# A change to a kernel

A Trainium2 kernel in raw Bass. Each change is traced through the code before it is run; then its result is given, and at the end why.

## The inputs

From the reference program:

~~~python
D_MODEL = 1024
BATCH = 1
SEQ = 1024
DEPTH = 2
GRID_W = 64
CTX_LEN = 256
N_MIXERS = 2
D_RNN = 1024
RG_HEADS = 8
RG_BLOCK = D_RNN // RG_HEADS
RG_CONV = 4
RG_C = 8.0
POOL_WINDOWS = (2, 4, 8, 16)
N_POOL_GROUPS = len(POOL_WINDOWS)
POOL_GROUP = D_MODEL // N_POOL_GROUPS
D_FF = 3 * D_MODEL
FFN_CONV = 3
N_MOD = 6
N_RG_LAYERS = (DEPTH + 1) // 2
N_POOL_LAYERS = DEPTH // 2
EPS = 1e-6
kernel_name = "hybrid_rglru_pool_dit_trunk"
_drawn_inputs = setup_inputs
def setup_inputs(seed: int = 0) -> dict:
    key = jax.random.key(seed)
    ks = iter(jax.random.split(key, 32))
    f32 = jnp.float32
    def nrm(shape, scale):
        return jax.random.normal(next(ks), shape, f32) * scale
    a0 = jax.random.uniform(next(ks), (N_RG_LAYERS, 2, D_RNN), f32, 0.9, 0.999)
    return {
        "x": nrm((BATCH, SEQ, D_MODEL), 1.0),
        "c": nrm((BATCH, D_MODEL), 1.0),
        "ctx": nrm((BATCH, CTX_LEN, D_MODEL), 1.0),
        "c_ctx": nrm((D_MODEL,), 1.0),
        "ada_w": nrm((DEPTH, D_MODEL, N_MOD * D_MODEL), 0.5 * D_MODEL ** -0.5),
        "ada_b": nrm((DEPTH, N_MOD * D_MODEL), 0.01),
        "norm_pre_mix": 1.0 + nrm((DEPTH, D_MODEL), 0.05),
        "norm_post_mix": 1.0 + nrm((DEPTH, D_MODEL), 0.05),
        "norm_pre_ffn": 1.0 + nrm((DEPTH, D_MODEL), 0.05),
        "norm_post_ffn": 1.0 + nrm((DEPTH, D_MODEL), 0.05),
        "rg_w_in": nrm((N_RG_LAYERS, D_MODEL, 2 * D_RNN), D_MODEL ** -0.5),
        "rg_conv_w": nrm((N_RG_LAYERS, RG_CONV, D_RNN), RG_CONV ** -0.5),
        "rg_conv_b": nrm((N_RG_LAYERS, D_RNN), 0.01),
        "rg_gate_a_w": nrm((N_RG_LAYERS, 2, RG_HEADS, RG_BLOCK, RG_BLOCK), RG_BLOCK ** -0.5),
        "rg_gate_a_b": nrm((N_RG_LAYERS, 2, D_RNN), 0.01),
        "rg_gate_x_w": nrm((N_RG_LAYERS, 2, RG_HEADS, RG_BLOCK, RG_BLOCK), RG_BLOCK ** -0.5),
        "rg_gate_x_b": nrm((N_RG_LAYERS, 2, D_RNN), 0.01),
        "rg_lambda": jnp.log(a0) - jnp.log1p(-a0),
        "rg_w_out": nrm((N_RG_LAYERS, D_RNN, D_MODEL), D_RNN ** -0.5),
        "pool_w": nrm((N_POOL_LAYERS, N_POOL_GROUPS, POOL_GROUP, POOL_GROUP), POOL_GROUP ** -0.5),
        "pool_b": nrm((N_POOL_LAYERS, D_MODEL), 0.01),
        "pool_scale": 1.0 + nrm((N_POOL_LAYERS, D_MODEL), 0.1),
        "ffn_w_up": nrm((DEPTH, D_MODEL, 2 * D_FF), D_MODEL ** -0.5),
        "ffn_conv_w": nrm((DEPTH, FFN_CONV, D_FF), FFN_CONV ** -0.5),
        "ffn_conv_b": nrm((DEPTH, D_FF), 0.01),
        "ffn_w_down": nrm((DEPTH, D_FF, D_MODEL), D_FF ** -0.5),
    }
def setup_inputs(seed=0):
    import zlib
    import numpy as np
    out = dict(_drawn_inputs(seed))
    spreads = {}
    factors = {'ctx': 4.244,
     'norm_post_mix': 2.679,
     'norm_post_ffn': 2.917,
     'rg_conv_b': 6.093,
     'rg_gate_a_b': 39.289,
     'rg_gate_x_b': 23.543,
     'pool_b': 8.0,
     'ffn_conv_b': 8.0}
    for name, (base, spread) in spreads.items():
        noise = np.random.default_rng([zlib.crc32(name.encode()), seed]).standard_normal(out[name].shape)
        drawn = base * np.exp(spread * noise) if base else spread * noise
        out[name] = __import__('jax').numpy.asarray(drawn.astype(out[name].dtype))
    for name, factor in factors.items():
        out[name] = (out[name] * factor).astype(out[name].dtype)
    return out
~~~

## The kernel

This version passes the check below. Parts that the changes do not touch are left out, as marked.

~~~python
from contextlib import ExitStack
import concourse.bass as bass
from concourse import mybir
P = 128
D = 1024
T = 1024
NC_ = 256
KT = D // P
HF = 512
NH = 8
FJ = 3 * D // P
GW = 64
# ... lines 13 to 26 left out
BAND_AT = [0]
# ... lines 28 to 30 left out
ADA0 = 16
# ... lines 32 to 34 left out
LINE = 512
FR = LINE / 1024
# ... lines 37 to 40 left out
def build_trunk(nc, xT, ctxT, params, ada, wA, wB, wC, gatew, poolw, poolcnt, ident_in, outT):
    with ExitStack() as top:
        def sb(name, shape, dt=F32, scope=top):
            return scope.enter_context(nc.sbuf_tensor(name, shape, dt))
        def sem(name):
            return top.enter_context(nc.semaphore(name))
        def overlay(*plan):
            with ExitStack() as scope:
                out = []
                for n, item in enumerate(plan):
                    if isinstance(item, tuple):
                        out.append(sb(*item, scope=scope))
                    else:
                        sb(f"gap_{plan[-1][0]}_{n}", [P, int(item * 256)], scope=scope)
            return out
        M = sb("M", [P, LINE // 4 - 32])
        WC_lo, F_lo, F_lo_last = overlay(
            ("WC_lo", [P, D], F32R), ("F_lo", [P, T], F32R), ("F_lo_last", [P, T], F32R))
# ... lines 59 to 65 stand in the diff
        silu_c = sb("silu_c", [P, KT, 2])
        cA = sb("cA", [P, 4, KT])
        cG = sb("cG", [P, 4, KT])
        pbs = sb("pbs", [P, KT])
        dM = sb("dM", [P, 4])
        ident = sb("ident", [P, P])
        ones = sb("ones", [P, P])
        eps = sb("eps", [P, 1])
        rms = sb("rms", [P, KT])
        rstd = sb("rstd", [P, KT])
        rms_c = sb("rms_c", [P, 2])
        rstd_c = sb("rstd_c", [P, 2])
# ... lines 78 to 85 stand in the diff
            ("IB0", [P, TA]), ("IB1", [P, TA]), ("TH0", [P, TA]), ("TH1", [P, TA]), ("gw", [P, 4, P]))
# ... lines 87 to 93 stand in the diff
        T2_raw, = overlay(72, ("T2_raw", [P, KT // 2, HF]))
        T3_raw, = overlay(88, ("T3_raw", [P, KT // 2, HF]))
        T1_raw, = overlay(104, ("T1_raw", [P, KT // 2, HF]))
        Ub, V, F_hi, t1, U2, So_hi, So_lo, E = overlay(
            112, ("Ub", [P, T + 2]), FR - 1 / 32, ("V", [P, T]), ("F_hi", [P, T], F32R), ("t1", [P, HF]), ("U2", [P, HF]),
            ("So_hi", [P, 3 * HF], F32R), ("So_lo", [P, 3 * HF], F32R), ("E", [P, KT, P]))
        So_raw, = overlay(134 + FR, ("So_raw", [P, 3 * HF]))
# ... lines 101 to 111 left out
        OPS = {"11": (W_hi["A"], W_lo["A"], 0), "12": (W_hi["A"], W_lo["A"], HF),
# ... lines 113 to 128 left out
        def ready_at(name, t, first=False):
# ... lines 130 to 142 left out
        OUT = {"11": 2, "12": 3, "S4": 6, "S1": 7, "S2": 2, "S3": 3, "22": 2}
# ... lines 144 to 146 left out
        pool_w, spare = overlay(128 + FR, ("pool_w", [P, 2, D]), ("spare", [P, 2 * D], F32R))
        cc, cnt_row = overlay(145 + FR, ("cc", [P, 3, len(WINDOWS) * KT]), ("cnt_row", [P, P]))
        cnt3, = overlay(120 + FR, ("cnt3", [P, T]))
        cnt = (raw["C"][:], cnt1[:], Ub[:, 0:T], cnt3[:])
        ps = top.enter_context(nc.psum_tensor("ps", [P, 8, 512], F32))
        AB01, AB23, AB45, AB67 = (ps[:, b:b + 2, :] for b in (0, 2, 4, 6))
# ... lines 153 to 159 stand in the diff
        w_ready = {s: sem(f"w_ready_{s}") for s in "ABC"}
        made, op_hi, op_ready, op_done = sem("combined"), sem("op_hi"), sem("op_ready"), sem("op_done")
        t_raw, t_hi, t_lo, t4_lo = sem("t_raw"), sem("t_hi"), sem("t_lo"), sem("t4_lo")
# ... lines 163 to 165 left out
        unit_done = {s: sem(f"unit_done_{s}") for s in "AB"}
        extra_done = sem("extra_done")
# ... lines 168 to 174 stand in the diff
        sq_made, sum_even, sum_odd = ([sem(f"{n}{h}") for h in range(2)] for n in ("sq_made", "sum_even", "sum_odd"))
        sum_both, sum_last = ([sem(f"{n}{h}") for h in range(2)] for n in ("sum_both", "sum_last"))
# ... lines 177 to 185 stand in the diff
        extra_full, extra_hi, extra_ready, out0_done = sem("extra_full"), sem("extra_hi"), sem("extra_ready"), sem("out0_done")
        y_scaled, y_evac = sem("y_scaled"), sem("y_evac")
# ... lines 188 to 205 left out
        def col(name, n=0, w=1):
            c = _COLS[name] + n
            return par[:, bass.ds(c, w)]
# ... lines 209 to 239 left out
        def adds_to(q, h, chain, pairs, tree=0):
# ... lines 241 to 253 left out
        def both_to(q, h):
            return trees_to(q, h)
# ... lines 256 to 261 stand in the diff
                return (sq4[:, p % 4] if q == 4 else sq6[:, p]), 0
            if q % 2 == 0 and q:
                return (acc + tuple(S))[p % 4], p // 4 * HF
            return acc[p] if p < 2 else S[p % 2], h * HF
        def square_cols(q, h, p):
            src, at = square_slot(q, h, p)
            return src[:, at:at + HF]
        def ssq_bank(q, h):
            return 2 if q in (3, 7) else 6 + h if q == 4 else 4 + h
        def rb_bank(q, h):
# ... lines 272 to 277 stand in the diff
            eng.wait_ge(x_new[m % 2], 8 * i + 4 * h + m // 2 + 1)
        @block.sync
        def _(sp_):
            def load_raw(s, n):
                if not (isinstance(n, int) and n == 0):
                    sp_.wait_ge(w_ready[s], n)
                if s != "C" and isinstance(n, int) and n >= NH + REPEATED:
                    n -= REPEATED
                sp_.dma_start(raw[s][:], {"A": wA, "B": wB, "C": wC}[s][n]).then_inc(raw_full[s], 16)
# ... lines 287 to 291 left out
            def load_unit(e):
                if isinstance(e, int) and e < 4:
                    sp_.wait_ge(red_made, 4 * NH + (0, 0, 2, 1)[e])
                else:
                    sp_.wait_ge(red_made, 4 * NH + e - 2)
                    if isinstance(e, int) and e == 4:
# ... lines 298 to 330 stand in the diff
                if not last:
                    sp_.wait_ge(gate_done, 4 * hd + 4)
                    sp_.dma_start(gw[:], gatew[hd + 1]).then_inc(gw_full, 16)
                load_raw("B", hd + 2)
# ... lines 335 to 340 left out
            def load_extra(L):
# ... lines 342 to 345 left out
                sp_.dma_start(raw["C"][:], wA[N_STD - REPEATED + FJ * L + 1]).then_inc(extra_full, 16)
# ... lines 347 to 444 left out
        def _(pe):
            def product(s, w_cols, pieces, first=True, last=True):
                for w, part in ((W_hi[s], 0), (W_hi[s], 1), (W_lo[s], 0)):
                    for out, hi, lo in pieces:
                        mm = pe.matmul(out, w[:, w_cols:w_cols + P], (hi, lo)[part],
                                       start=first and w is W_hi[s] and part == 0,
                                       stop=last and w is W_lo[s])
                return mm
            def piece(banks, hi, lo, k, h):
                return banks[:, h], hi[:, k, hs(h)], lo[:, k, hs(h)]
            def ada_direct(out):
                pe.wait_ge(e_full, 32)
                pe.wait_ge(e1_full, 32)
                for i, tile in enumerate((E, E_first)):
                    for k in range(KT):
                        mm = pe.matmul(out[:, i:i + 1], tile[:, k], silu_c[:, k, 0:1], start=k == 0, stop=k == KT - 1)
                mm.then_inc(ada_out, 1)
            def unit(s, n, banks):
                pe.wait_ge(w_ready[s], n + 1)
# ... lines 464 to 487 stand in the diff
                    mm = pe.matmul(out[:, i:i + 1], red[:, i], ones[:, 0:1], start=True, stop=True)
                mm.then_inc(ada_out, 1)
            def column_sums(q, h, src, at, first, last):
                for t in range(4):
                    mm = pe.matmul(ps[:, ssq_bank(q, h), 4 * h + t:4 * h + t + 1], src[:, at + t * P:at + t * P + P],
                                   ones[:, 0:1], start=first and t == 0, stop=last and t == 3)
                if last:
                    mm.then_inc(ssq_done[h], 1)
            def square_sums(q, h):
                last, total = square_slot(q, h, KT - 1), square_slot(q, h, 0)
                kind = form(q, h)
                if kind == "chain":
                    end = chain_end(q, h)
                    if q % 2 == 0:
                        for p in range(end, KT):
                            pe.wait_ge(sq_made[h], 8 * q + p + 1)
                            column_sums(q, h, *square_slot(q, h, p), p == end, False)
                    pe.wait_ge(sum_even[h], evens_to(q + 1, h))
                    column_sums(q, h, *total, q == 1 or end == KT, q != 1 or end == KT)
                    if q == 1 and end < KT:
                        pe.wait_ge(sq_made[h], 8 * q + KT)
                        column_sums(q, h, *last, False, True)
                elif kind == "late":
                    for n in range(4):
                        if n < 2:
                            pe.wait_ge((sum_even, sum_odd)[n][h], (evens_to, odds_to)[n](q + 1, h))
                        else:
                            pe.wait_ge(sq_made[h], 8 * q + n + 5)
                        column_sums(q, h, *square_slot(q, h, n if n < 2 else n + 4), n == 0, n == 3)
                elif kind == "pool":
                    pe.wait_ge(sum_odd[h], odds_to(q + 1, h))
                    column_sums(q, h, *total, True, True)
                elif kind == "tree":
                    pe.wait_ge(sum_last[h], trees_to(q + 1, h))
                    column_sums(q, h, *total, True, True)
                else:
                    pe.wait_ge(acc_copied, 1)
                    column_sums(q, h, *total, True, True)
            def add_squares(q, h, ps_):
                for p in ps_:
                    pe.wait_ge(sq_made[h], 8 * q + p + 1)
                    pe.matmul(ps[:, 5], ident[:], square_cols(q, h, p), start=p == 0, stop=p == KT - 1)\
                        .then_inc(acc_done, 1)
            def spread(q, h):
                pe.wait_ge(rstd_made[h], q + 1)
                for t in range(4):
                    mm = pe.matmul(ps[:, rb_bank(q, h), t * P:t * P + P],
                                   rstd[:, 4 * h + t:4 * h + t + 1].to_broadcast([P, P]), ident[:],
                                   start=True, stop=True)
                mm.then_inc(rb_done[h], 1)
# ... lines 538 to 575 stand in the diff
                    ada_columns(4 * hd, 4, ps[:, 3, 0:4])
                    pe.wait_ge(g_made, hd)
                    unit("B", hd, AB67)
                pe.wait_ge(gw_full, 16 * hd + 16)
                pe.wait_ge(u_made, hd + 1)
                for gi in range(4):
                    if gi == 0:
                        pe.wait_ge(rec_evac, hd + 1)
                    elif gi == 1:
                        pe.wait_ge(ada_added, hd + 1)
# ... lines 586 to 588 left out
                    for out, src in ((ps[:, b, 0:NC_], u[:, 0:NC_]), (ps[:, b + 1], u[:, LAT:LAT + HF]),
                                     (ps[:, b + 2], u[:, LAT + HF:TA])):
                        mm = pe.matmul(out, gw[:, gi], src, start=True, stop=True)
                    mm.then_inc(gate_done, 1)
                if not last:
# ... lines 594 to 596 left out
                    for k in range(KT):
                        pieces = [piece(ps[:, 1:3, :], H_hi, H_lo, k, h) for h in range(2)]
# ... lines 599 to 607 stand in the diff
            head(NH - 1, last=True)
            def wait_gated(h, k):
# ... lines 610 to 613 left out
            for m in range(KT):
# ... lines 615 to 622 left out
                for k in range(KT - 1):
                    if m == 0:
                        wait_gated(0, k)
                    mm = product(s, k * P, [piece(ps[:, m:m + 1], H_hi, H_lo, k, 0)], k == 0, False)
# ... lines 627 to 632 left out
            for m in range(KT):
# ... lines 634 to 636 left out
                for k in range(KT):
# ... lines 638 to 650 left out
                    mm = product(s, k * P, [(ps[:, m % 4], H_hi[:, k, hs(1)], H_lo[:, k, hs(1)])],
# ... lines 652 to 827 left out
            def window_sums(n):
# ... lines 829 to 847 left out
                for i in tiles:
# ... lines 849 to 851 left out
                    for z in (ZT_hi, ZT_lo):
                        split = z is ZT_hi and r0 < covered < r1
                        for a0, a1 in ((r0, covered), (covered, r1)) if split else ((r0, r1),):
                            at = BAND_AT[g] + (a0 - (2 * i - w // 2 + 1)) * GW
                            mm = pe.matmul(out[:, (a0 - 8 * h) * GW:(a1 - 8 * h) * GW], z[:, i, mt * P:mt * P + P],
# ... lines 857 to 861 left out
                for i in own:
                    less_count(ZT_hi, i, start=False, stop=False)
                    mm = less_count(ZT_lo, i, start=False, stop=i == own[-1])
# ... lines 865 to 881 left out
        def _(act):
            A = act.activation
            def round_hi(s, n):
                act.wait_ge(raw_full[s], 16 * n + 16)
                if not (isinstance(n, int) and n == 0):
                    act.wait_ge(unit_done[s], n)
                A(W_hi[s][:], raw[s][:], ACT.Copy).then_inc(w_hi[s], 1)
# ... lines 889 to 894 left out
            def round_op(name, L, j):
                t = step_at(L, j)
                dst, _, at = OPS[name]
# ... lines 898 to 900 left out
                else:
# ... lines 902 to 904 left out
                    if name == "S3":
                        act.wait_ge(made, made_at("S3", t))
# ... lines 907 to 910 left out
                A(dst[:, at:at + HF], src[:, src_at:src_at + HF], ACT.Copy).then_inc(op_hi, 1)
            def square(q, h, p, src, scale=1.0, bias=0.0):
                if q in (1, 2):
                    if h == 1 and p == 0:
                        act.wait_ge(ssq_done[0], q + 1)
                elif q in (4, 6):
                    if h == 1 and p == 0:
                        act.wait_ge(ssq_done[1], q)
# ... lines 919 to 926 stand in the diff
                    act.wait_ge((sum_even, sum_odd)[p % 2][h], (evens_to, odds_to)[p % 2](q, h) + p // 2 - 1)
                A(square_cols(q, h, p), src, ACT.Square, scale=scale, bias=bias).then_inc(sq_made[h], 1)
            def norm_root(q, h):
                act.wait_ge(ssq_done[h], q + 1)
                A(rms[:, 4 * h:4 * h + 4], ps[:, ssq_bank(q, h), 4 * h:4 * h + 4], ACT.Sqrt, scale=1.0 / D,
                  bias=eps[:, 0:1]).then_inc(rms_made[h], 1)
            def fill_h(i, L, ffn_part, h, ks=range(KT)):
                for k in ks:
                    act.wait_ge(x_scaled, 16 * i + 8 * h + k + 1)
                    c = 48 * L + 24 * ffn_part + k
                    if k % 2 == 0:
                        A(H_hi[:, k, hs(h)], Y[:, k, hs(h)], ACT.Identity, bias=M[:, c:c + 1]).then_inc(h_hi, 1)
                    else:
                        A(Y[:, k, hs(h)], Y[:, k, hs(h)], ACT.Identity, bias=M[:, c:c + 1]).then_inc(affine_made, 1)
                        act.wait_ge(affine_made, AFFINE_BASE[i] + 4 * h + k // 2 + 1)
                        A(H_hi[:, k, hs(h)], Y[:, k, hs(h)], ACT.Copy).then_inc(h_hi, 1)
            act.wait_ge(par_full, 16)
            A(silu_c[:], col("cond", 0, 16).rearrange("p (k v) -> p k v", v=2), ACT.Silu).then_inc(silu_done, 1)
            A(sp[:, 0], col("lam", 0, 16), ACT.Abs).then_inc(softplus_step, 1)
            act.wait_ge(softplus_step, 1)
# ... lines 947 to 972 stand in the diff
                A(H_hi[:, k, hs(h)], Y[:, k, hs(h)], ACT.Copy).then_inc(h_hi, 1)
            def head(hd, last=False):
# ... lines 975 to 979 left out
                A(rec[:, 2 + LAT:2 + TA], flat(ps[:, 1:3, :]), ACT.Copy).then_inc(rec_evac, 1)
# ... lines 981 to 988 left out
                if last:
                    act.wait_ge(unit_done["B"], hd + 1)
# ... lines 991 to 1264 left out
        def _(pool):
            TT = pool.tensor_tensor
            def lo_of_unit(s, n):
                pool.wait_ge(w_hi[s], n + 1)
                TT(W_lo[s][:], raw[s][:], W_hi[s][:].bitcast(F32), ALU.subtract).then_inc(w_ready[s], 1)
# ... lines 1270 to 1272 left out
            def lo_of_odd(i, h, ks=range(1, KT, 2)):
                for k in ks:
                    pool.wait_ge(h_hi, H_BASE[FILL[i]] + 8 * h + k + 1)
                    TT(H_lo[:, k, hs(h)], Y[:, k, hs(h)], H_hi[:, k, hs(h)].bitcast(F32), ALU.subtract)\
                        .then_inc(h_ready[1], 1)
            def odd_sum(q, h, p):
# ... lines 1279 to 1281 left out
                to = square_cols(q, h, 1)
# ... lines 1283 to 1302 left out
            def combine(name, L, j):
# ... lines 1304 to 1312 left out
                else:
                    pool.wait_ge(made, made_at(before, t))
                if name != "S3" and not (isinstance(t, int) and t == 1):
                    pool.wait_ge(op_done, done_at(name, t - 1))
                TT(dst, a, b, op).then_inc(made, 1)
            def fill_ffn(L, h):
                if h == 1 - L:
                    pool.wait_ge(ssq_done[1], 2)
# ... lines 1321 to 1323 left out
            pool.memset(ones[:], 1.0).then_inc(memset_done, 1)
            pool.memset(eps[:], EPS).then_inc(memset_done, 1)
            pool.memset(s_exp[:], 0.0).then_inc(memset_done, 1)
            def first_sums(h):
                for p in range(1, KT):
                    pool.wait_ge(sq_made[h], p + 1)
                    if p > 1:
# ... lines 1331 to 1351 stand in the diff
                ms = pool.memset(t, 0.0)
            ms.then_inc(zeros_ready, 1)
            def gated_lo(h, k):
                pool.wait_ge(h_hi, gated_at(h, k))
                TT(H_lo[:, k, hs(h)], Y[:, k, hs(h)], H_hi[:, k, hs(h)].bitcast(F32), ALU.subtract)\
                    .then_inc(gated_pool, 1)
            def head(hd, last=False):
# ... lines 1359 to 1365 left out
                for d in range(1 if last else 2):
                    pool.wait_ge(gate_evac, 4 * hd + 2 * d + 2)
                    TT(IB[d][:], IB[d][:], u[:], ALU.mult).then_inc(iu_made, 1)
# ... lines 1369 to 1400 left out
            def lo_of_op(name, L, j):
                t = step_at(L, j)
                hi, lo, at = OPS[name]
# ... lines 1404 to 1520 left out
        def _(dve):
            TT, STT, TS = dve.tensor_tensor, dve.scalar_tensor_tensor, dve.tensor_scalar
# ... lines 1523 to 1581 left out
            def coefs(i, L, ffn_part):
                a, o = 48 * L + 24 * ffn_part, 8 * L
                STT(cA[:, i], M[:, a + 8:a + 16], 1.0,
                    col(("npre_mix", "npre_ffn")[ffn_part], o, 8), ALU.add, ALU.mult)
# ... lines 1586 to 1591 left out
            def scale_tiles(i, q, h, src, fill=True, ks=range(KT)):
                dve.wait_ge(rb_done[h], q + 1)
                for k in ks:
                    STT(Y[:, k, hs(h)], src[:, k, hs(h)], cA[:, i, k:k + 1], ps[:, rb_bank(q, h)],
                        ALU.mult, ALU.mult).then_inc(x_scaled, 1)
                    if fill and k % 2:
                        e = k - 1
                        c = {0: 0, 1: 24, 3: 72}[i] + e
                        dve.wait_ge(h_hi, H_BASE[FILL[i]] + 8 * h + e + 1)
                        STT(H_lo[:, e, hs(h)], Y[:, e, hs(h)], M[:, c:c + 1], H_hi[:, e, hs(h)].bitcast(F32),
                            ALU.add, ALU.subtract).then_inc(h_ready[0], 1)
# ... lines 1603 to 1625 left out
            dve.reciprocal(sp[:, 6], sp[:, 4]).then_inc(softplus_step, 1)
            TT(sp[:, 3], sp[:, 3], sp[:, 1], ALU.mult).then_inc(softplus_step, 1)
            dve.wait_ge(softplus_step, 10)
            TT(sp[:, 3], sp[:, 3], sp[:, 6], ALU.mult).then_inc(softplus_step, 1)
            TS(sp[:, 7], col("lam", 0, 16), -1.0, 0.0, ALU.mult, ALU.max).then_inc(softplus_step, 1)
            dve.wait_ge(softplus_step, 12)
            TT(sp[:, 3], sp[:, 3], sp[:, 7], ALU.add).then_inc(softplus_step, 1)
            dve.wait_ge(softplus_step, 13)
            dve.wait_ge(memset_done, 3)
# ... lines 1635 to 1685 stand in the diff
                    dve.wait_ge(conv_step, 3 * hd + tap)
                    STT(u[:], rec[:, tap:tap + TA], col("rg_conv_w", tap * NH + hd), u[:], ALU.mult, ALU.add)\
                        .then_inc(conv_step if tap < 3 else u_made, 1)
            def scans(hd, d, iu=iu_made):
                n = 2 * hd + d + 1
                dve.wait_ge(sqrt_made, n)
                STT(TH[d][:], RA[d][:], 1.0, TH[d][:], ALU.add, ALU.mult).then_inc(mult_made, 1)
                dve.wait_ge(mult_made, n)
                dve.wait_ge(iu, n if iu is iu_made else 1)
                TT(IB[d][:], IB[d][:], TH[d][:], ALU.mult).then_inc(b_made, 1)
# ... lines 1696 to 1698 left out
                dve.tensor_tensor_scan(h[0], a[0], b[0], 0.0, ALU.mult, ALU.add).then_inc(scan_ctx, 1)
# ... lines 1700 to 2027 left out
    ada = np.concatenate([out_tiles(a["ada_w"][i]) for i in range(2)])
# ... lines 2029 to 2044 left out
~~~

## The check

Each version is built for the chip and then run in the instruction-level simulator with its race detector on. The run must end, and the outputs must be finite and agree with the reference within bounds. A version can fail by a data race, a semaphore race, a deadlock, NaN or inf, wrong values, a read of memory that it has not written, or a refusal by the build. The simulator fills memory that was never written with NaN and refuses most reads of bytes that still belong to an earlier tile. The race detector takes semaphore waits and drains, with what follows from them, as order. Queue order serves between TensorE's matmuls and transposes, except in the row-tile case below; on another engine it does not order a compute instruction's write after an earlier compute instruction's read, whatever the distance. It also counts as data races, when nothing orders them, two engines on one PSUM bank and 32-partition quadrant, reads included; two matmuls from different row tiles of one tiling mode into one bank and quadrant; and two Pool instructions in which different Q7 cores both read or both write the same 16 partitions, the cores being counted from each operand's start partition. A wait on an engine's compute instruction covers its earlier compute instructions. Most reads of SBUF or PSUM bytes last written under another tensor's name are refused, padding included.

## Change 1, to the kernel above

~~~diff
--- before.py
+++ after.py
@@ -59,7 +59,9 @@
         rawC, S1, rawA = sb("rawC", [P, D]), sb("S1", [P, T]), sb("rawA", [P, D])
         Y = sb("Y", [P, KT, T])
         raw = {"A": rawA, "B": sb("rawB", [P, D]), "C": rawC}
-        W_hi = {s: sb(f"W{s}_hi", [P, D], F32R) for s in "ABC"}
+        W_hi = {s: sb(f"W{s}_hi", [P, D], F32R) for s in "AB"}
+        W_hi["C"], = overlay(("WC_hi", [P, D], F32R))
+        sq0 = sb("sq0", [P, T])
         W_lo = {"A": sb("WA_lo", [P, D], F32R), "B": sb("WB_lo", [P, D], F32R), "C": WC_lo}
         S = [sb("S0", [P, T]), S1]
         par = sb("par", [P, NPAR])
@@ -78,8 +80,8 @@
         s_tanh = sb("s_tanh", [P, 2 * NH])
         s_exp = sb("s_exp", [P, 2 * NH])
         H_hi, H_lo = overlay(("H_hi", [P, KT, T], F32R), ("H_lo", [P, KT, T], F32R))
-        ada_first, ctx_x, ctx_sq, diag_c = overlay(
-            ("ada_first", [P, ADA0, D]), ("ctx_x", [P, KT, NC_]), ("ctx_sq", [P, KT, NC_]), ("diag_c", [P, 2, P]))
+        ctx_x, ctx_sq = overlay(64, ("ctx_x", [P, KT, NC_]), ("ctx_sq", [P, KT, NC_]))
+        ada_first, = overlay(96 + FR, ("ada_first", [P, 3, 4, D]))
         rec, u, RA0, Hc_hi, Hc_lo, RA1, IB0, IB1, TH0, TH1, gw = overlay(
             64, ("rec", [P, TA + 3]), ("u", [P, TA]), ("RA0", [P, TA]), 1.25,
             ("Hc_hi", [P, KT, NC_], F32R), ("Hc_lo", [P, KT, NC_], F32R), ("RA1", [P, TA]),
@@ -87,7 +89,7 @@
         RA, IB, TH = (RA0, RA1), (IB0, IB1), (TH0, TH1)
         quad, red = overlay(128 + FR, ("quad", [P, 4, D]), ("red", [P, 4, P]))
         sp, Mc, cAc = overlay(144 + FR, ("sp", [P, 8, 2 * NH]), ("Mc", [P, ADA0]), ("cAc", [P, KT]))
-        ada_part, = overlay(132, ("ada_part", [P, 2, 10, P]))
+        ada_part, ada_row = overlay(56, ("ada_part", [P, 2, 4, P]), 2, ("ada_row", [P, 4 * P]))
         X, = overlay(64, ("X", [P, KT, T]))
         T2_hi, T2_lo, T3_hi, T3_lo, T1_hi, T1_lo = overlay(
             64, *((f"T{n}_{part}", [P, KT // 2, HF], F32R) for n in (2, 3, 1) for part in ("hi", "lo")))
@@ -153,7 +155,7 @@
         par_full, ctx_full, const_full = sem("par_full"), sem("ctx_full"), sem("const_full")
         x_full = [sem(f"x_full{q}") for q in range(4)]
         x1_full = [sem(f"x1_full{q}") for q in range(4)]
-        ada_first_full = [sem(f"ada_first_full{q}") for q in range(4)]
+        ada_first_full = [sem(f"ada_first_full{q}") for q in range(5)]
         e_full, e1_full = sem("ada_full"), sem("ada_unit1_full")
         raw_full = {s: sem(f"raw_full_{s}") for s in "ABC"}
         w_hi = {s: sem(f"w_hi_{s}") for s in "ABC"}
@@ -168,7 +170,8 @@
         gw_full, gate_done, gate_evac = sem("gw_full"), sem("gate_done"), sem("gate_evac")
         memset_done, zeros_ready = sem("memset_done"), sem("zeros_ready")
         silu_done, softplus_step, lam_ready = sem("silu_done"), sem("softplus_step"), sem("lam_ready")
-        part_step = sem("ada_part_step")
+        part_step, rows_done, rows_copied = sem("ada_part_step"), sem("ada_rows_done"), sem("ada_rows_copied")
+        ada_cols, first_added, first_coef = sem("ada_first_cols"), sem("ada_first_added"), sem("ada_first_coef")
         quad_full, quad_step = sem("ada_quad_full"), sem("ada_quad_step")
         e_mul, red_made = sem("ada_mul"), sem("ada_red_made")
         ada_out, ada_added, coef_ready = sem("ada_out"), sem("ada_added"), sem("coef_ready")
@@ -177,9 +180,8 @@
         acc_done, acc_copied = sem("acc_done"), sem("acc_copied")
         ssq_done, rms_made = ([sem(f"{n}{h}") for h in range(2)] for n in ("ssq_done", "rms_made"))
         rstd_made, rb_done = ([sem(f"{n}{h}") for h in range(2)] for n in ("rstd_made", "rb_done"))
-        csq_made, cssq_done, crms_made = sem("ctx_sq_made"), sem("ctx_ssq_done"), sem("ctx_rms_made")
-        crstd_made, cdiag_made, crb_done = sem("ctx_rstd_made"), sem("ctx_diag_made"), sem("ctx_rb_done")
-        cscaled, caffine, chi, hc_ready = sem("ctx_scaled"), sem("ctx_affine"), sem("ctx_hi"), sem("ctx_h_ready")
+        csq_made, ctx_norm_step = sem("ctx_sq_made"), sem("ctx_norm_step")
+        caffine, chi, hc_ready = sem("ctx_affine"), sem("ctx_hi"), sem("ctx_h_ready")
         x_scaled, affine_made, h_hi = sem("x_scaled"), sem("affine_made"), sem("h_hi")
         h_ready = (sem("h_ready_even"), sem("h_ready_odd"))
         gated_dve, gated_pool = sem("gated_ready_dve"), sem("gated_ready_pool")
@@ -256,6 +258,8 @@
         def trees_to(q, h):
             return sum(form(n, h) == "tree" for n in range(q))
         def square_slot(q, h, p):
+            if q == 0:
+                return (rawC, sq0, S[0], S[1])[p % 4], p // 4 * HF
             if q in (1, 2):
                 return (sq1, sq2)[q - 1][:, p], 0
             if q in (4, 6) and h == 0:
@@ -272,6 +276,13 @@
             if q == 0:
                 return 4 + h
             return 3 if q in (3, 7) and h == 0 else 6 + h
+        def first_units_of(g):
+            return (2 * g, 2 * g + 1, KT + 2 * g, KT + 2 * g + 1)
+        def wait_coef(eng, g):
+            if g < 3:
+                eng.wait_ge(first_coef, g + 1)
+            else:
+                eng.wait_ge(coef_ready, 1)
         def wait_h(eng, fill, h, k):
             eng.wait_ge(h_ready[k % 2], 8 * (fill // 2) + 4 * h + k // 2 + 1)
         def wait_new(eng, i, h, m):
@@ -298,33 +309,38 @@
                         sp_.wait_ge(ada_out, NH + 3)
                 dst, full = (E_first, e1_full) if isinstance(e, int) and e in (1, 3) else (E, e_full)
                 sp_.dma_start(dst[:], ada[48 + e].rearrange("p (k m) -> p k m", k=KT)).then_inc(full, 16)
-            def load_first(q):
-                sp_.dma_start(ada_first[:, 4 * q:4 * q + 4], ada[4 * q:4 * q + 4].rearrange("u p c -> p u c"))\
-                   .then_inc(ada_first_full[q], 16)
+            def load_first(g):
+                for half in range(2):
+                    u = KT * half + 2 * g
+                    sp_.dma_start(ada_first[:, g % 3, 2 * half:2 * half + 2], ada[u:u + 2].rearrange("u p c -> p u c"))\
+                       .then_inc(ada_first_full[g + half if g == 0 else g + 1], 16)
             def load_x(q, dst, full):
                 sp_.dma_start(dst[:, 2 * q:2 * q + 2], xT[:, 2 * q:2 * q + 2]).then_inc(full[q], 16)
             def load_x_half(h, full):
                 for q in range(4):
                     sp_.dma_start(Y[:, 2 * q:2 * q + 2, hs(h)], xT[:, 2 * q:2 * q + 2, hs(h)]).then_inc(full[q], 16)
             sp_.dma_start(par[:], params).then_inc(par_full, 16)
+            sp_.dma_start(ident[:], ident_in).then_inc(const_full, 16)
+            load_first(0)
+            load_x_half(0, x_full)
+            load_first(1)
+            load_raw("A", 0)
+            load_raw("B", 0)
             sp_.dma_start(ctx_x[:], ctxT).then_inc(ctx_full, 16)
-            load_first(0)
-            load_first(1)
-            sp_.dma_start(ident[:], ident_in).then_inc(const_full, 16)
-            load_x_half(0, x_full)
             load_first(2)
+            sp_.wait_ge(rows_done, 1)
             load_first(3)
-            load_raw("A", 0)
             load_x_half(1, x1_full)
-            load_raw("B", 0)
+            sp_.wait_ge(rows_done, 2)
             sp_.dma_start(gw[:], gatew[0]).then_inc(gw_full, 16)
             load_raw("A", 1)
             load_raw("B", 1)
+            sp_.wait_ge(ssq_done[1], 1)
             last_rows = rawC[:].rearrange("p (i s c) -> p s i c", s=2, c=P)
             for half, w in ((0, wA), (1, wB)):
                 sp_.dma_start(last_rows[:, half], w[NH:NH + 4, :, D - P:D].rearrange("i p c -> p i c"))\
                    .then_inc(extra_full, 16)
-            sp_.wait_ge(ada_out, 1)
+            sp_.wait_ge(part_step, 16)
             load_quad(0)
             def head_loads(hd, last=False):
                 load_raw("A", hd + 2)
@@ -464,24 +480,19 @@
                 for k in range(KT):
                     mm = product(s, k * P, [piece(banks, H_hi, H_lo, k, h) for h in range(2)], k == 0, k == KT - 1)
                 mm.then_inc(unit_done[s], 1)
-            def first_units(h, context):
-                units = (("A", ps[:, 1:3, :]), ("B", AB67))
-                order = [(u, k) for k in range(KT) for u in units]
-                if h:
-                    order = [(u, k) for u in units for k in range(KT)]
-                for (s, banks), k in order:
-                    if k == 0:
+            def first_pieces(h, order):
+                banks = {"A": ps[:, 1:3, :], "B": AB67}
+                for s, k in order:
+                    if h == 0 and k == 0:
                         pe.wait_ge(w_ready[s], 1)
                     wait_h(pe, 0, h, k)
-                    if (h, s, k) == (0, "A", 4):
-                        spread(0, 1)
-                    mm = product(s, k * P, [piece(banks, H_hi, H_lo, k, h)], k == 0, k == KT - 1)
+                    mm = product(s, k * P, [piece(banks[s], H_hi, H_lo, k, h)], k == 0, k == KT - 1)
                     if h and k == KT - 1:
-                        if s == "A":
-                            pe.wait_ge(hc_ready, 1)
-                            for j in range(KT):
-                                mm = product(s, j * P, [(context, Hc_hi[:, j], Hc_lo[:, j])], j == 0, j == KT - 1)
                         mm.then_inc(unit_done[s], 1)
+            def first_context(context):
+                for k in range(KT):
+                    pe.wait_ge(hc_ready, k // 2 + 1)
+                    product("A", k * P, [(context, Hc_hi[:, k], Hc_lo[:, k])], k == 0, k == KT - 1)
             def ada_columns(n_red, n, out):
                 pe.wait_ge(red_made, n_red)
                 for i in range(n):
@@ -538,38 +549,67 @@
             def norm(q, h):
                 square_sums(q, h)
                 spread(q, h)
-            def ada_tile(n):
-                for k in range(KT):
-                    pe.matmul(ps[:, 2, 2 * n:2 * n + 2], ada_first[:, n, k * P:k * P + P], silu_c[:, k],
-                              start=k == 0, stop=k == KT - 1)
-            def part_columns(steps, first, n, at):
-                pe.wait_ge(part_step, steps)
-                for i in range(n):
+            def ada_rows(g, ks, units=slice(0, 4)):
+                n = units.stop - units.start
+                out = ps[0:2, 0, units.start * P:units.stop * P].rearrange("v (u m) -> v u m", u=n)
+                for k in ks:
+                    mm = pe.matmul(out, silu_c[:, k], ada_first[:, g % 3, units, k * P:k * P + P],
+                                   start=k == 0, stop=k == KT - 1)
+                if units.stop == 4 and KT - 1 in ks:
+                    mm.then_inc(rows_done, 1)
+            def row_columns(g, copied, made):
+                pe.wait_ge(rows_copied, copied)
+                for i, u in enumerate(first_units_of(g)):
+                    mm = pe.matmul(ps[:, 3, 2 * u:2 * u + 2], ada_row[0:2, i * P:i * P + P], ident[0:2, 0:2],
+                                   start=True, stop=True)
+                mm.then_inc(made, 1)
+            def part_columns(g):
+                pe.wait_ge(part_step, 16)
+                for i, u in enumerate(first_units_of(g)):
                     for v in range(2):
-                        c = 2 * (first + i) + v
-                        mm = pe.matmul(ps[:, 2, c:c + 1], ada_part[:, v, at + i], ones[:, 0:1], start=True, stop=True)
-                return mm
+                        c = 2 * u + v
+                        mm = pe.matmul(ps[:, 3, c:c + 1], ada_part[:, v, i], ones[:, 0:1], start=True, stop=True)
+                mm.then_inc(ada_cols, 1)
+            def pairs(ks):
+                return [(s, k) for k in ks for s in "AB"]
             pe.wait_ge(memset_done, 3)
             pe.wait_ge(silu_done, 1)
-            pe.wait_ge(ada_first_full[0], 16)
-            ada_tile(0)
-            pe.wait_ge(csq_made, 2)
+            for half in range(2):
+                pe.wait_ge(ada_first_full[half], 16)
+                ada_rows(0, range(KT), slice(2 * half, 2 * half + 2))
+            pe.wait_ge(const_full, 16)
+            row_columns(0, 1, ada_cols)
+            square_sums(0, 0)
+            pe.wait_ge(ada_first_full[2], 32)
+            ada_rows(1, range(3))
+            spread(0, 0)
+            ada_rows(1, range(3, KT))
+            first_pieces(0, pairs((0,)))
+            row_columns(1, 2, ada_cols)
+            first_pieces(0, pairs((1,)))
+            pe.wait_ge(csq_made, 4)
             for t in range(2):
-                mm = pe.matmul(ps[:, 0, t:t + 1], diag_c[:, t], ones[:, 0:1], start=True, stop=True)
-            mm.then_inc(cssq_done, 1)
-            for n in range(1, 4):
-                ada_tile(n)
-            pe.wait_ge(cdiag_made, 1)
-            pe.matmul(ps[:, 3, 0:NC_], ones[:], diag_c[:], start=True, stop=True).then_inc(crb_done, 1)
-            part_columns(16, 4, 4, 0)
-            square_sums(0, 0)
-            pe.wait_ge(ada_first_full[2], 16)
-            ada_tile(8)
-            ada_tile(9)
-            part_columns(32, 10, 2, 4)
-            spread(0, 0)
-            part_columns(48, 12, 4, 6).then_inc(ada_out, 1)
+                mm = pe.matmul(ps[:, 3, 32 + t:33 + t], ctx_sq[:, 0, t * P:t * P + P], ones[:, 0:1],
+                               start=True, stop=True)
+            mm.then_inc(ctx_norm_step, 1)
+            pe.wait_ge(ada_first_full[4], 32)
+            ada_rows(3, range(4))
+            pe.wait_ge(ctx_norm_step, 3)
+            for t in range(2):
+                mm = pe.matmul(ps[:, 3, NC_ + t * P:NC_ + t * P + P], rstd_c[:, t:t + 1].to_broadcast([P, P]), ident[:],
+                               start=True, stop=True)
+            mm.then_inc(ctx_norm_step, 1)
+            first_pieces(0, pairs((2, 3)))
+            ada_rows(3, range(4, KT))
+            part_columns(2)
+            row_columns(3, 3, ada_out)
+            first_pieces(0, pairs((4, 5)))
             square_sums(0, 1)
+            first_pieces(0, pairs((6, 7)))
+            spread(0, 1)
+            first_context(ps[:, 0, 0:NC_])
+            first_pieces(1, pairs(range(5)))
+            first_pieces(1, [(s, k) for s in "AB" for k in range(5, KT)])
             def head(hd, last=False):
                 if not (isinstance(hd, int) and hd == 0):
                     pe.wait_ge(gate_evac, 4 * hd)
@@ -599,9 +639,6 @@
                         pieces.append((ps[:, 0, 0:NC_], Hc_hi[:, k], Hc_lo[:, k]))
                         mm = product(s, k * P, pieces, k == 0, k == KT - 1)
                     mm.then_inc(unit_done[s], 1)
-            pe.wait_ge(ada_added, 1)
-            for h in range(2):
-                first_units(h, ps[:, 0, 0:NC_])
             head(0)
             with pe.Fori(1, NH - 1) as hd:
                 head(hd)
@@ -919,8 +956,8 @@
                     if (q, h) == (4, 0) and p > 3:
                         act.wait_ge(acc_done, p - 3)
                 elif q == 0:
-                    if p >= 4:
-                        act.wait_ge(sum_odd[h], p - 2)
+                    if h == 1 and p == 0:
+                        act.wait_ge(ssq_done[0], 1)
                 elif p < 2:
                     act.wait_ge(ssq_done[1], q)
                 elif p >= 4:
@@ -947,26 +984,45 @@
             A(sp[:, 1], sp[:, 0], ACT.Exp, scale=-1.0).then_inc(softplus_step, 1)
             act.wait_ge(softplus_step, 3)
             A(sp[:, 3], sp[:, 2], ACT.Ln).then_inc(softplus_step, 1)
-            act.wait_ge(ctx_full, 16)
-            A(ctx_sq[:], ctx_x[:], ACT.Square).then_inc(csq_made, 1)
-            act.wait_ge(memset_done, 3)
-            act.wait_ge(cssq_done, 1)
-            A(rms_c[:], ps[:, 0, 0:2], ACT.Sqrt, scale=1.0 / D, bias=eps[:, 0:1]).then_inc(crms_made, 1)
+            def copy_rows(n):
+                act.wait_ge(rows_done, n)
+                A(ada_row[0:2, :], ps[0:2, 0, :], ACT.Copy).then_inc(rows_copied, 1)
+            def context_pair(g):
+                wait_coef(act, g)
+                for k in (2 * g, 2 * g + 1):
+                    A(ctx_x[:, k], ctx_x[:, k], ACT.Identity, scale=cAc[:, k:k + 1], bias=Mc[:, k:k + 1])\
+                        .then_inc(caffine, 1)
+                act.wait_ge(caffine, 2 * g + 2)
+                A(Hc_hi[:, 2 * g:2 * g + 2], ctx_x[:, 2 * g:2 * g + 2], ACT.Copy).then_inc(chi, 1)
             for m in range(KT):
                 act.wait_ge(x_full[m // 2], 16)
                 square(0, 0, m, Y[:, m, hs(0)])
+                if m == 5:
+                    copy_rows(1)
+            act.preload_act_table(ACT.Sqrt)
+            act.wait_ge(memset_done, 3)
             norm_root(0, 0)
             round_hi("A", 0)
+            round_hi("B", 0)
+            fill_h(0, 0, 0, 0, (0, 1))
+            act.wait_ge(ctx_full, 16)
+            A(ctx_sq[:], ctx_x[:], ACT.Square).then_inc(csq_made, 1)
+            copy_rows(2)
+            fill_h(0, 0, 0, 0, (2, 3))
+            act.wait_ge(ctx_norm_step, 1)
+            A(rms_c[:], ps[:, 3, 32:34], ACT.Sqrt, scale=1.0 / D, bias=eps[:, 0:1]).then_inc(ctx_norm_step, 1)
             for m in range(KT):
                 act.wait_ge(x1_full[m // 2], 16)
                 square(0, 1, m, Y[:, m, hs(1)])
-            round_hi("B", 0)
-            act.wait_ge(coef_ready, 1)
-            fill_h(0, 0, 0, 0, (0, 1))
+            copy_rows(3)
+            act.wait_ge(ctx_norm_step, 5)
+            context_pair(0)
+            context_pair(1)
+            fill_h(0, 0, 0, 0, (4, 5))
             norm_root(0, 1)
-            fill_h(0, 0, 0, 0, range(2, KT))
-            act.wait_ge(caffine, KT)
-            A(Hc_hi[:], ctx_x[:], ACT.Copy).then_inc(chi, 1)
+            context_pair(2)
+            fill_h(0, 0, 0, 0, (6, 7))
+            context_pair(3)
             fill_h(0, 0, 0, 1)
             def gated_hi(h, k):
                 act.wait_ge(gy_made, k + 1)
@@ -1331,21 +1387,26 @@
                         pool.wait_ge(sum_odd[h], p - 1)
                     to = square_cols(0, h, 0)
                     TT(to, to, square_cols(0, h, p), ALU.add).then_inc(sum_odd[h], 1)
-            first_sums(0)
+            def context_lo(g):
+                pool.wait_ge(chi, g + 1)
+                TT(Hc_lo[:, 2 * g:2 * g + 2], ctx_x[:, 2 * g:2 * g + 2], Hc_hi[:, 2 * g:2 * g + 2].bitcast(F32),
+                   ALU.subtract).then_inc(hc_ready, 1)
             lo_of_unit("A", 0)
+            lo_of_unit("B", 0)
+            lo_of_odd(0, 0, (1,))
+            for n, half in enumerate((4, 2, 1)):
+                pool.wait_ge(csq_made, n + 1)
+                TT(ctx_sq[:, 0:half], ctx_sq[:, 0:half], ctx_sq[:, half:2 * half], ALU.add).then_inc(csq_made, 1)
+            lo_of_odd(0, 0, (3,))
             first_sums(1)
-            lo_of_unit("B", 0)
-            pool.wait_ge(coef_ready, 1)
-            pool.wait_ge(cscaled, 1)
-            for k in range(KT):
-                pool.tensor_scalar(ctx_x[:, k], ctx_x[:, k], cAc[:, k:k + 1], Mc[:, k:k + 1], ALU.mult, ALU.add)\
-                    .then_inc(caffine, 1)
-                if k % 2:
-                    lo_of_odd(0, 0, (k,))
-            pool.wait_ge(chi, 1)
-            TT(Hc_lo[:], ctx_x[:], Hc_hi[:].bitcast(F32), ALU.subtract).then_inc(hc_ready, 1)
+            context_lo(0)
+            context_lo(1)
+            lo_of_odd(0, 0, (5,))
+            context_lo(2)
+            lo_of_odd(0, 0, (7,))
+            context_lo(3)
             lo_of_odd(0, 1)
-            pool.wait_ge(hc_ready, 1)
+            pool.wait_ge(hc_ready, 4)
             pool.wait_ge(rb_done[1], 1)
             for t in (rec[:, 0:2], rec[:, 2 + NC_:2 + LAT], rec[:, 2 + TA:3 + TA],
                       *(b[:, NC_:LAT] for b in (*RA, *IB))):
@@ -1635,51 +1696,65 @@
             TS(s_tanh[:], sp[:, 3], 0.5 * RG_C, None, ALU.mult)
             TS(s_exp[:], sp[:, 3], -RG_C, None, ALU.mult).then_inc(lam_ready, 1)
             TT(pbs[:], col("pool_b", 0, 8), col("pool_scale", 0, 8), ALU.mult)
-            dve.wait_ge(csq_made, 1)
-            dve.tensor_reduce(diag_c[:].rearrange("p t c -> p (t c)"), ctx_sq[:].rearrange("p k t -> p t k"),
-                              mybir.AxisListType.X, ALU.add).then_inc(csq_made, 1)
-            def context_diagonal():
-                dve.wait_ge(const_full, 16)
-                dve.wait_ge(crms_made, 1)
-                dve.reciprocal(rstd_c[:], rms_c[:]).then_inc(crstd_made, 1)
-                dve.wait_ge(crstd_made, 1)
-                TT(diag_c[:], ident[:].unsqueeze(1).to_broadcast([P, 2, P]),
-                   rstd_c[:].unsqueeze(2).to_broadcast([P, 2, P]), ALU.mult).then_inc(cdiag_made, 1)
-            dve.wait_ge(silu_done, 1)
-            def ada_parts(first, n, at, step):
-                dve.wait_ge(ada_first_full[first // 4], 16)
-                for k in range(KT):
-                    if step == 4:
-                        context_diagonal()
+            def first_coefs(g):
+                if g < 3:
+                    dve.wait_ge(ada_cols, g + 1)
+                else:
+                    dve.wait_ge(ada_out, 1)
+                def of(t):
+                    return t.rearrange("p (s k) -> p s k", s=2)[:, :, 2 * g:2 * g + 2]
+                made = ps[:, 3, 0:2 * ADA0].rearrange("p (m v) -> p v m", v=2)
+                bias = of(col("ada_b", 0, ADA0))
+                TT(of(M[:, 0:ADA0]), of(made[:, 0]), bias, ALU.add)
+                TT(of(Mc[:]), of(made[:, 1]), bias, ALU.add).then_inc(first_added, 1)
+                dve.wait_ge(first_added, g + 1)
+                at = slice(KT + 2 * g, KT + 2 * g + 2)
+                norm = col("npre_mix", 2 * g, 2)
+                scaled = STT(cA[:, 0, 2 * g:2 * g + 2], M[:, at], 1.0, norm, ALU.add, ALU.mult)
+                if g == 3:
+                    scaled.then_inc(ada_added, 1)
+                STT(cAc[:, 2 * g:2 * g + 2], Mc[:, at], 1.0, norm, ALU.add, ALU.mult)\
+                    .then_inc(first_coef if g < 3 else coef_ready, 1)
+                wait_coef(dve, g)
+            def ada_parts(ks):
+                dve.wait_ge(ada_first_full[3], 32)
+                for k in ks:
                     for v in range(2):
-                        rows, s_k = ada_first[:, first:first + n, k * P:k * P + P], silu_c[:, k, v:v + 1]
-                        total = ps[:, (1, 7)[v], 0:n * P].rearrange("p (u m) -> p u m", u=n)
+                        step = 2 * k + v
+                        rows, s_k = ada_first[:, 2, :, k * P:k * P + P], silu_c[:, k, v:v + 1]
+                        total = ps[:, (2, 7)[v]].rearrange("p (u m) -> p u m", u=4)
                         if step > 1:
                             dve.wait_ge(part_step, step - 1)
                         if k == 0:
                             TS(total, rows, s_k, None, ALU.mult).then_inc(part_step, 1)
                         else:
-                            STT(total if k < KT - 1 else ada_part[:, v, at:at + n], rows, s_k, total,
+                            STT(total if k < KT - 1 else ada_part[:, v], rows, s_k, total,
                                 ALU.mult, ALU.add).then_inc(part_step, 1)
-                        step += 1
-            ada_parts(4, 4, 0, 0)
-            ada_parts(10, 2, 4, 16)
+            dve.wait_ge(silu_done, 1)
+            for p in range(1, KT):
+                dve.wait_ge(sq_made[0], p + 1)
+                if p > 1:
+                    dve.wait_ge(sum_odd[0], p - 1)
+                to = square_cols(0, 0, 0)
+                TT(to, to, square_cols(0, 0, p), ALU.add).then_inc(sum_odd[0], 1)
+            first_coefs(0)
             norm_scale(0, 0)
-            ada_parts(12, 4, 6, 32)
-            dve.wait_ge(crb_done, 1)
-            TT(ctx_x[:], ctx_x[:], ps[:, 3, 0:NC_].unsqueeze(1).to_broadcast([P, KT, NC_]), ALU.mult)\
-                .then_inc(cscaled, 1)
-            dve.wait_ge(ada_out, 1)
-            first = ps[:, 2, 0:2 * ADA0].rearrange("p (m v) -> p m v", v=2)
-            TT(M[:, 0:ADA0], first[:, :, 0], col("ada_b", 0, ADA0), ALU.add)
-            TT(Mc[:], first[:, :, 1], col("ada_b", 0, ADA0), ALU.add).then_inc(ada_added, 1)
-            dve.wait_ge(ada_added, 1)
-            coefs(0, 0, 0)
-            STT(cAc[:], Mc[:, 8:16], 1.0, col("npre_mix", 0, 8), ALU.add, ALU.mult).then_inc(coef_ready, 1)
-            dve.wait_ge(coef_ready, 1)
-            scale_tiles(0, 0, 0, Y, ks=range(4))
+            scale_tiles(0, 0, 0, Y, ks=(0, 1))
+            ada_parts(range(2))
+            first_coefs(1)
+            scale_tiles(0, 0, 0, Y, ks=(2, 3))
+            ada_parts(range(2, 5))
+            dve.wait_ge(ctx_norm_step, 2)
+            dve.reciprocal(rstd_c[:], rms_c[:]).then_inc(ctx_norm_step, 1)
+            ada_parts(range(5, KT))
+            dve.wait_ge(ctx_norm_step, 4)
+            TT(ctx_x[:], ctx_x[:], ps[:, 3, NC_:2 * NC_].unsqueeze(1).to_broadcast([P, KT, NC_]), ALU.mult)\
+                .then_inc(ctx_norm_step, 1)
+            first_coefs(2)
+            scale_tiles(0, 0, 0, Y, ks=(4, 5))
+            first_coefs(3)
             norm_scale(0, 1)
-            scale_tiles(0, 0, 0, Y, ks=range(4, KT))
+            scale_tiles(0, 0, 0, Y, ks=(6, 7))
             scale_tiles(0, 0, 1, Y)
             def convolve(hd):
                 for tap in range(1, 4):
~~~

### Trace

1. Hunks in order.
- `WC_hi` becomes an overlay; new `sq0` is allocated after it.
- `ctx_x`, `ctx_sq` move to 64 KiB; `ada_first` becomes [P,3,4,D] at 96.5 KiB; `diag_c` goes.
- `ada_part` [P,2,4,P] at 56 KiB; new `ada_row` at 62 KiB.
- Semaphores: a fifth `ada_first_full`; new `rows_done`, `rows_copied`, `ada_cols`, `first_added`, `first_coef`, `ctx_norm_step`; seven context semaphores go.
- `square_slot` for q=0 uses `rawC, sq0, S[0], S[1]`; helpers `first_units_of`, `wait_coef`.
- SP: `load_first(g)` into slot g%3; new load order and waits.
- PE: `first_pieces` (banks 1, 2, 6, 7), `first_context` and `ada_rows` (bank 0), `row_columns`, `part_columns` and the context norm (bank 3); `wait_ge(ada_added, 1)` goes.
- ACT: q=0 square wait, `copy_rows`, `context_pair`, `preload_act_table`.
- Pool: `first_sums(0)` goes; tree sum of `ctx_sq`; `context_lo`.
- DVE: half-0 square sums, `first_coefs(g)`, `ada_parts` on banks 2 and 7.

2. Space. `overlay` releases its scope on return, so `sq0` (4 KiB) takes the bytes of `WC_hi` (4 KiB) and the overlay base does not move. `ada_first` is 3·4·4 KiB = 48 KiB, from 96.5 to 144.5, ending where `sp` starts. Semaphores: six added, seven removed. The definition of `preload_act_table` and the first write of `WC_hi` are not printed.

3. `ada_first` slots: 0 is 96.5–112.5, 1 is 112.5–128.5, 2 is 128.5–144.5.
- `load_first(3)` reuses slot 0 behind `sp_.wait_ge(rows_done, 1)`. That increment sits on the last matmul of group 0, and a wait covers earlier PE instructions.
- `TA` is not printed. The `gw` load stands behind `rows_done` 2, which covers the PE reads of slot 1.
- `quad` at 128.5 equals slot 2; `load_quad(0)` waits `part_step` 16, the last DVE read of that slot.
- Counts: g=0 gives 16 each to semaphores 0 and 1; g=1, 2, 3 give 32 to semaphores 2, 3, 4. Every wait is for the full total.

4. `ada_part` at 56–60 KiB lies on `H_lo[:, 6]` (32+24). DVE writes `H_lo[:, 6, hs(0)]` in `scale_tiles(..., ks=(6, 7))`, after `first_coefs(3)` waits `ada_out` 1, which follows `part_columns(2)` on PE. `ada_row` at 62–64 lies on the second half of `H_lo[:, 7]`, written by Pool in `lo_of_odd(0, 1)`, downstream of the same wait. `copy_rows(2)` and `(3)` rewrite `ada_row` behind `rows_done` 2 and 3, whose matmuls follow the previous `row_columns`. All ordered.

5. Square slots for q=0: p=0..3 use columns 0:512 of four tensors, p=4..7 columns 512:1024, the same for both halves. Half 1 starts behind `act.wait_ge(ssq_done[0], 1)`, which follows the sums of half 0. DVE gives `sum_odd[0]` seven increments, as `first_sums(0)` did. The DMA into `rawC` waits `ssq_done[1]` 1. `form` and `odds_to` are left out.

6. Bank 0. Group 0 runs two accumulation groups in turn, columns 0:256 then 256:512. The Trainium skill, PSUM — Partial Sum Buffer, says a start clears written-bits and leaves data; the first group is finished by then, so its sums survive. `ada_rows(1)` follows `rows_copied` 1, `ada_rows(3)` follows `rows_copied` 2, `first_context` follows `rows_copied` 3. Each output is at most 512 fp32 columns. No conflict here.

7. Banks 2 and 7. DVE uses them in `ada_parts`; `first_pieces(0, ...)` takes `banks[:, 0]`, that is 1 and 6. Half 1 writes 2 and 7 behind `wait_h(pe, 0, 1, 0)`, `h_ready[0]` ≥ 5, incremented by DVE after all `ada_parts`. Closed by that wait.

8. Bank 3, accesses in turn.
- `row_columns(0)` writes, `ada_cols`=1; `first_coefs(0)` reads.
- `row_columns(1)` follows `first_pieces(0, pairs((0,)))`, which waits `h_ready[0]` ≥ 1, a DVE increment after `first_coefs(0)`. Ordered.
- `ada_cols`=2 releases `first_coefs(1)`, whose two `TT` read `ps[:, 3, 0:32]` on all 128 partitions.
- PE next writes `ps[:, 3, 32 + t:33 + t]`, also 128 partitions.

9. Is that PE write ordered against the reads of `first_coefs(1)`? PE has two waits after `row_columns(1)`.
- `wait_h(pe, 0, 0, 1)` is `h_ready[1]` ≥ 1: Pool `lo_of_odd(0, 0, (1,))`, behind `h_hi` for k=1, behind `x_scaled` 2. That DVE increment precedes `first_coefs(1)`.
- `csq_made` ≥ 4: three Pool adds behind ACT's `Square` of `ctx_x`. ACT issues it after `fill_h(..., (0, 1))`, again knowing DVE only up to `x_scaled` 2, and before `fill_h(..., (2, 3))`.
In the other direction DVE waits only `ada_cols` 2, an increment earlier than this matmul. The columns are disjoint, but the check counts two engines on one bank and quadrant. The Trainium skill, PSUM — Partial Sum Buffer, states that different addresses in one bank and quadrant still collide. No printed wait orders the pair: a data race, whatever the schedule.

10. Bank 3, further on. ACT's `Sqrt` of columns 32:34 comes after `ctx_norm_step` 1 and after `x_scaled` 4, so it is clear of both engines. The context spread waits `ctx_norm_step` 3. Two more pairs are open:
- `part_columns(2)` waits `part_step` 16, but DVE's `TT(ctx_x[:], ctx_x[:], ps[:, 3, NC_:2 * NC_]...)` is issued after that increment, and PE never waits `ctx_norm_step` 5 first.
- `row_columns(3, 3, ada_out)` waits `rows_copied` 3, which ACT gives before `act.wait_ge(ctx_norm_step, 5)`. Meanwhile `first_coefs(2)`, released by `ada_cols` 3, reads the bank.

11. Same-engine neighbours. On DVE, `first_added` orders the `M` and `Mc` writes before the `STT`s, and `wait_coef(dve, g)` orders `cA` before `scale_tiles`. `ada_parts` step n waits `part_step` n−1, covering step n−2 on the same total. Pool's `ctx_sq` adds wait `csq_made` 1, 2, 3 in turn. ACT waits `caffine` 2g+2 before copying to `Hc_hi`. `ada_added`, `coef_ready` and `ada_out` each still get one increment in this prologue.

12. Progress. `ctx_norm_step` runs PE 1, ACT 2, DVE 3, PE 4, DVE 5, each behind the previous value. ACT's step needs `x_scaled` 4, given before DVE waits for 2. `rows_done` 3 needs `h_ready` for k=2 and 3; Pool's `lo_of_odd(0, 0, (3,))` precedes `first_sums(1)`. `hc_ready` reaches 4 before Pool blocks on `rb_done[1]`, and `spread(0, 1)` precedes `first_context`. No cycle shows up to the pair of step 9.

13. Weighing. Space, SBUF aliasing, banks 0, 2 and 7 and the counts close, but for the left-out parts named in steps 2, 3 and 5. First met is step 9: the context sum matmul into bank 3 against the reads of `first_coefs(1)`. The two pairs of step 10 are of the same kind and come later. A build refusal would precede them, but no printed operand breaks a stated rule. The forecast is a data race, a PSUM bank conflict on bank 3.

Verdict before the run: it fails with a data race (chance of passing: 5 in 100).

### Result

The version failed with a data race.

~~~text
PsumBankConflict: PSUM bank conflict (core 0): PE WRITE(ps) and the earlier DVE READ(ps) both use PSUM bank 3, partitions 0-31, and nothing orders them: the earlier instruction is DVE instruction #34 and engine PE is only synchronized with DVE instructions through #28.
Prior Instruction I-6084 : DVE TensorTensor out=[dt.float32@Mc_set+2:[[16, 128], [8, 2], [1, 2]]] in=[dt.float32@ps_set+1541:[[4096, 128], [16, 2], [2, 2]], dt.float32@par_set+2:[[472, 128], [8, 2], [1, 2]]] op=AluOpType.add  update:S[ada_first_added]++1
Current Instruction I-516 :  PE Matmult wait:S[ctx_sq_made]>=4 out=[dt.float32@ps_set+1568:[[4096, 128], [1, 1]]] in=[dt.float32@ones_set:[[128, 128], [1, 1]], dt.float32@ctx_sq_set:[[2048, 128], [1, 128]]] start_tensor_calc=True stop_tensor_calc=True tile_size=(128, 128) tile_position=(0, 0) 
~~~

## Trying a fix

Step 9 found it: I-516, the bank 3 context sum waiting `ctx_sq_made` 4, meets I-6084, the `Mc` add of `first_coefs(1)`, DVE #34, with PE synchronized through #28. `first_added` 2 closes it; step 10's pairs need `ctx_norm_step` 5 and `first_added` 3.

~~~diff
--- before.py
+++ after.py
@@ -588,4 +588,5 @@
             row_columns(1, 2, ada_cols)
             first_pieces(0, pairs((1,)))
+            pe.wait_ge(first_added, 2)
             pe.wait_ge(csq_made, 4)
             for t in range(2):
@@ -602,5 +603,7 @@
             first_pieces(0, pairs((2, 3)))
             ada_rows(3, range(4, KT))
+            pe.wait_ge(ctx_norm_step, 5)
             part_columns(2)
+            pe.wait_ge(first_added, 3)
             row_columns(3, 3, ada_out)
             first_pieces(0, pairs((4, 5)))
~~~

Each `first_added` increment sits on the second bank 3 read of its group, and `ctx_norm_step` 5 on the read of the context spread, so all three PE writes follow them. DVE reaches each increment using only PE signals issued before the new wait, so no cycle appears. No count or space changes. Left-out lines, the narrow matmuls on two partitions and faults hidden behind the first race remain the risk, yet passing is more likely. Chance of passing: 75 in 100.

The patched version passed the check.

The pass confirms that the three waits leave no race that the check sees, and no deadlock; the patched version was not run on a chip. It cures the fault: every new wait follows a DVE read of bank 3 that the next PE write must not meet. The waits for step 10's pairs were not tested alone. Given up is PE's freedom to run past `first_coefs(1)`, the `ctx_x` multiply and `first_coefs(2)`, which also holds back the products behind them. The change's layout and order of work stay.

## Why change 1 failed

The rule, from the Trainium skill, PSUM — Partial Sum Buffer: two engines on one bank and 32-partition quadrant need an order, even on disjoint columns.

Before the change, the context sums used bank 0 and the columns of `first` bank 2, and DVE read those columns once, behind `ada_out` 1. The change put both on bank 3 and read the columns in four groups between PE's writes.

A chip is exposed too: that page gives `PSUM_COLLISION`, status 1004, and wrong read data when such accesses overlap; not run on a chip.

The trace in hindsight. Step 9 decided it and named the reported pair. Step 1, "seven context semaphores go", is false: six go (`cssq_done`, `crms_made`, `crstd_made`, `cdiag_made`, `crb_done`, `cscaled`). Step 2, "six added, seven removed", is false: seven are added, the fifth `ada_first_full` included, and six removed. Step 1, "`ctx_x`, `ctx_sq` move to 64 KiB", is false: they already started there, behind the old `ada_first` of 16·4 KiB. Step 8's "read `ps[:, 3, 0:32]`" is too wide: that is the range of the view, and the two `TT` of `first_coefs(1)` read eight of its columns, 4 to 7 and 20 to 23; the bank and the partitions are as it says. The result settles that the build accepts `preload_act_table`. Step 3's `gw` item rested on the unprinted `TA`, step 5 on the left-out `form` and `odds_to`. Step 10's pairs were not reported by the first run; the patched version orders both, and no run shows either alone.

To carry over. When a change packs several small results into spare columns of one PSUM bank, list every access to that bank in turn. For each access, find the wait that orders it against the accesses of every other engine to the same bank and 32-partition quadrant, reads and writes alike; disjoint columns give no protection.
